# A change to a kernel

A Trainium2 kernel in Tile. Each change is traced through the code before it is run; then its result is given, and at the end why.

## The inputs

From the reference program:

~~~python
D_MODEL = 1024
BATCH = 1
SEQ = 512
DEPTH = 1
DEC_BATCH = 8
DEC_SEQ = 8
PAST_LEN = 4096
PAGE_SIZE = 128
N_META = 16
CHUNK = 64
CONV_W = 4
RMS_EPS = 1e-6
GDN_HEADS = 4
GDN_DK = 128
GDN_DV = 128
GDN_WIDTH = GDN_HEADS * GDN_DV
GDN_CONV_DIM = GDN_HEADS * (2 * GDN_DK + GDN_DV)
MLSTM_HEADS = 4
MLSTM_DK = 128
MLSTM_DV = 128
MLSTM_WIDTH = MLSTM_HEADS * MLSTM_DV
MLSTM_CONV_DIM = 2 * MLSTM_HEADS * MLSTM_DK
IN_SPLITS = (GDN_HEADS * GDN_DK, GDN_HEADS * GDN_DK, GDN_HEADS * GDN_DV, GDN_HEADS, GDN_HEADS, GDN_HEADS * GDN_DV,
             MLSTM_HEADS * MLSTM_DK, MLSTM_HEADS * MLSTM_DK, MLSTM_HEADS * MLSTM_DV, MLSTM_HEADS, MLSTM_HEADS, MLSTM_HEADS * MLSTM_DV,
             D_MODEL, D_MODEL)
N_IN = 2 * (GDN_HEADS * (2 * GDN_DK + 2 * GDN_DV + 2)) + 2 * D_MODEL
PEER_HEADS = 8
N_KEYS = 128
N_EXPERTS = N_KEYS * N_KEYS
PEER_TOPK = 16
PEER_DQ = 256
KEY_HALF = PEER_DQ // 2
PEER_BLOCK = 128
kernel_name = 'hybrid_gdn_mlstm_peer_step'
~~~

The reference program's inputs, by name, type and shape:

~~~text
x_prompt: float32 [1, 512, 1024]
x_sample: float32 [8, 8, 1024]
state_gdn_S: float32 [1, 8, 4, 128, 128]
state_gdn_conv: float32 [1, 8, 3, 1536]
state_mlstm_C: float32 [1, 8, 4, 128, 128]
state_mlstm_n: float32 [1, 8, 4, 128]
state_mlstm_m: float32 [1, 8, 4]
state_mlstm_conv: float32 [1, 8, 3, 1024]
meta_tokens: float32 [16, 1024]
norm_mix: float32 [1, 1024]
w_in: float32 [1, 1024, 6160]
conv_gdn: float32 [1, 4, 1536]
gdn_a_log: float32 [1, 4]
gdn_dt_bias: float32 [1, 4]
gdn_out_norm: float32 [1, 128]
conv_mlstm: float32 [1, 4, 1024]
mlstm_i_bias: float32 [1, 4]
mlstm_f_bias: float32 [1, 4]
mlstm_out_norm: float32 [1, 4, 128]
w_branch: float32 [1, 1024, 1024]
w_out: float32 [1, 1024, 1024]
norm_ffn: float32 [1, 1024]
peer_w_query: float32 [1, 1024, 2048]
peer_sub_keys: float32 [1, 8, 2, 128, 128]
peer_u: float32 [1, 16384, 1024]
peer_v: float32 [1, 16384, 1024]
norm_final: float32 [1024]
~~~

## The kernel

This version passes the check below. Parts that the changes do not touch are left out, as marked.

~~~python
# ... lines 1 to 3 stand in the diff
import concourse.tile as tile
from concourse import mybir
F32 = mybir.dt.float32
F32R = mybir.dt.float32r
BF = mybir.dt.bfloat16
F16 = mybir.dt.float16
I32 = mybir.dt.int32
U32 = mybir.dt.uint32
U8 = mybir.dt.uint8
AF = mybir.ActivationFunctionType
ALU = mybir.AluOpType
AX = mybir.AxisListType
PSUM = bass.MemoryType.PSUM
DRAM = bass.MemoryType.DRAM
P = 128
D = 1024
KC = D // P
NMETA = 16
LP = 528
NB, LS = 8, 8
T = LP + NB * LS
HT = T // 2
# ... lines 26 to 33 left out
NT = T - NMETA
PH = 8
NK = 128
TOPK = 16
SEG = [(256, NT - 256), (0, 256)]
NG = 128
ND = NT - NG
SEGD = [(0, ND)]
TBLK = [(t, min(P, ND - t)) for t in range(0, ND, P)]
GSC = 2.0 ** 15
TB = 16
TG = 8
NCAND = 8 * TOPK + 8
# ... lines 47 to 57 stand in the diff
    f = {}
    f["ident"] = np.eye(P)
    f["ones"] = np.ones((P, P))
    f["iota"] = np.broadcast_to(np.arange(P)[None, :], (P, P))
    f["maskp"] = np.where(s <= c, 0.0, NEG)
# ... lines 63 to 66 left out
    f["blks"] = ((s // LS == c // LS) & (s < 64) & (c < 64)) * 1.0
# ... lines 68 to 90 left out
PAR = {}
# ... lines 92 to 98 left out
class Net:
    def __init__(self, tc, I, O, dbg=None):
        self.tc, self.nc, self.I, self.O, self.dbg = tc, tc.nc, I, O, dbg or {}
        self.Sg = self.Cm = None
    def pool(self, name, bufs=1, **kw):
        return self.tc.tile_pool(name=name, bufs=bufs, **kw)
    def split(self, hi, lo, src, eng=None):
        self.last_hi = self.nc.scalar.activation(hi, src, AF.Copy)
        self.last_lo = (eng or self.nc.vector).tensor_sub(lo, src, hi.bitcast(F32))
    def mm3(self, out, wh, wl, xh, xl, start, stop):
        mm = self.nc.tensor.matmul
        mm(out, wh, xh, start=start, stop=False)
        mm(out, wh, xl, start=False, stop=False)
        self.last_mm = mm(out, wl, xh, start=False, stop=stop)
    def weights(self, src, n=KC, lo=None, pool=None):
        nc = self.nc
        raw = self.wraw.tile([P, n, P], F32, name="wr", tag="wr")
        self.last_raw = nc.sync.dma_start(raw, src)
        hi = self.whl.tile([P, n, P], F32R, name="wh", tag="wh")
        wl = self.whl.tile([P, n, P], F32R, name="wl", tag="wl")
        self.split(hi, wl, raw, lo)
        return hi, wl
    def rsqrt(self, v, work, tags=("rsq", "rst"), behind=None, **kw):
        nc = self.nc
        r = work.tile(list(v.shape), F32, name="rsq", tag=tags[0], **kw)
        t = work.tile(list(v.shape), F32, name="rst", tag=tags[1], **kw)
        root = nc.scalar.activation(r, v, AF.Sqrt)
        if behind is not None:
            self.after(root, behind)
        nc.vector.reciprocal(r, r)
        nc.vector.tensor_mul(t, r, r)
        nc.vector.tensor_mul(t, t, v)
        nc.vector.tensor_scalar(t, t, -0.5, 1.5, op0=ALU.mult, op1=ALU.add)
        nc.vector.tensor_mul(v, r, t)
    def rms_row(self, src, n, ps, pss, work):
        nc = self.nc
        row = ps.tile([1, 512], F32, name="rmsrow", tag="rmsbc")
# ... lines 136 to 140 left out
    def rms_add(self, row, src, k, work, bufs=2):
        nc = self.nc
        if k == 0:
            self.sqs = q = work.tile(list(src.shape), F32, name="rmssum", tag="rmssum", bufs=1)
        else:
            q = work.tile(list(src.shape), F32, name="rmssq", tag="rmssq", bufs=bufs)
        nc.scalar.activation(q, src, AF.Square)
        n = KC - 3
        if 0 < k <= n:
            nc.gpsimd.tensor_add(self.sqs, self.sqs, q)
        if k >= n:
            self.last_mm = nc.tensor.matmul(row, self.c("ones")[:, :1], q if k > n else self.sqs, start=k == n, stop=k == KC - 1)
    def rms_end(self, row, n, col, t, work):
# ... lines 154 to 156 left out
        rw = work.tile([1, n], F32, name="rmsrw", tag="rmsrw")
# ... lines 158 to 164 left out
        if nf < nb:
            nc.vector.memset(r, 1.0)
            w = n - nf * P
            nc.vector.tensor_scalar(r[:w, nf:], col[:w, nf:], 1.0 / D, EPS, op0=ALU.mult, op1=ALU.add)
        nc.vector.tensor_scalar(r[:, :nf], col[:, :nf], 1.0 / D, EPS, op0=ALU.mult, op1=ALU.add)
        self.rsqrt(r, work)
        for b in range(nb):
            w = min(P, n - b * P)
            nc.tensor.matmul(t[:, b * P:b * P + w], r[:w, b:b + 1].to_broadcast([w, P]), self.c("ident")[:w, :w],
                             start=True, stop=True)
        return t[:, :n]
    def c(self, name):
        o, w = CCOL[name]
        return self.cst0[:, o:o + w] if o < C0 else self.cst[:, o - C0:o - C0 + w]
# ... lines 179 to 181 left out
    def build(self):
        tc, nc, I, O = self.tc, self.nc, self.I, self.O
        self.right = ExitStack()
        with self.pool("const") as cp, self.pool("wraw", 3) as self.wraw, self.pool("whl", 2) as self.whl, \
                self.pool("spill", space=DRAM) as self.dp:
            self.cst0 = cp.tile([P, C0], F32, name="cst0")
# ... lines 188 to 200 stand in the diff
                self.gg = yp.tile([P, PH * TOPK], F32, name="gg")
                self.ga = yp.tile([P, PH * TOPK], F32, name="ga")
                with self.pool("x2") as xp:
# ... lines 204 to 213 stand in the diff
        self.xnl = [self.xp.tile([P, T], F32R, name=f"xnl{k}") for k in range(KC)]
        self.rb = self.xp.tile([P, T], F32, name="rb")
        with self.pool("nin", 1) as wp, self.pool("ninw", 3) as w2:
            one = wp.tile([P, 1], F32, name="one")
            nc.vector.memset(one, 1.0)
            nc.scalar.activation(one, one, AF.Copy)
            x = [wp.tile([P, T], F32, name=f"x{k}") for k in range(KC)]
            nc.scalar.dma_start(self.par0, I["par"][:, :PAR0])
            w0 = self.weights(I["w_in"][0])
            for k in range(KC):
                nc.sync.dma_start(x[k], I["xT"][:, k, :])
            for k in range(KC):
                g = self.p("norm_mix")[:, k:k + 1]
                nc.scalar.activation(self.xnh[k], x[k], AF.Copy, scale=g)
                nc.vector.scalar_tensor_tensor(self.xnl[k], x[k], g, self.xnh[k].bitcast(F32), op0=ALU.mult, op1=ALU.subtract)
            acc = [self.in_chunk(0, w0)]
            nc.sync.dma_start(self.cst0, I["cst"][:, :C0])
            nb = (T + P - 1) // P
            v = wp.tile([P, nb], F32, name="ss")
            nc.vector.memset(v, 1.0)
            for b in range(nb):
                n = min(P, T - b * P)
                t = w2.tile([P, D], F32, name="xt", tag="xt")
# ... lines 237 to 249 left out
                    nc.tensor.matmul(t[:, o:o + n], v[:n, b:b + 1].to_broadcast([n, P]), self.c("ident")[:n, :n], start=True, stop=True)
# ... lines 251 to 258 left out
    def in_chunk(self, i, w=None, o=0):
        wh, wl = w or self.weights(self.I["w_in"][i])
        ps = [self.pacc.tile([P, 512], F32, name=f"acc{j}", tag="acc") for j in range(2)]
        n = (T - o) // 2
        for k in range(KC):
            for j in range(2):
                sl = slice(o + j * n, o + (j + 1) * n)
                self.mm3(ps[j][:, :n], wh[:, k, :], wl[:, k, :], self.xnh[k][:, sl], self.xnl[k][:, sl], k == 0, k == KC - 1)
        return ps
    def conv_chunk(self, i, g, h, sq=None, ps=None):
        nc = self.nc
        ps = ps or self.in_chunk(i)
# ... lines 271 to 302 left out
    def load(self, g, bi, name, bufs=2):
# ... lines 304 to 309 left out
        cp, ps = self.colp, self.pmx
        w = cp.tile([P, KC, 16], F32, name="wsc")
        nc.sync.dma_start(w, self.I["w_sc"])
        wh = cp.tile([P, KC, 16], F32R, name="wsch")
        wl = cp.tile([P, KC, 16], F32R, name="wscl")
        self.split(wh, wl, w)
        row = cp.tile([16, T], F32, name="scrow", tag="rows", bufs=2)
# ... lines 317 to 322 left out
        pst = ps.tile([P, NBL, 16], F32, name="psc", tag="mx")
        for bi, (s0, n) in enumerate(BLK):
            nc.tensor.transpose(pst[:n, bi, :], row[:, s0:s0 + n], self.c("ident")[:16, :16])
# ... lines 326 to 328 left out
        for lo, hi, n in ((0, 1, 16), (1, 5, 128), (5, 6, 64)):
# ... lines 330 to 338 left out
        nc.scalar.activation(e, e, AF.Exp, scale=-1.0)
# ... lines 340 to 366 left out
        for lo, hi, n, tri, tot in ((0, 1, 16, "trip", "ones"), (1, 5, P, "trip", "ones"), (5, 6, 64, "tris", "blks")):
# ... lines 368 to 388 left out
        for dst, src in ((lf, gl[:, :, 4:8]), (li, logi)):
# ... lines 390 to 394 left out
                    nc.tensor.transpose(pr[:, o:o + n], src[:n, bi, :], self.c("ident")[:n, :n])
# ... lines 396 to 408 left out
            nc.tensor.transpose(pm[:, bi, :], m[:, s0:s0 + P], self.c("ident")[:H, :H])
# ... lines 410 to 412 left out
        for lo, hi, sel in ((0, 1, "selm"), (1, 5, "selp"), (5, 6, "sels")):
# ... lines 414 to 439 left out
        nc.scalar.activation(self.emx, mc, AF.Exp, scale=-1.0)
        rh = cp.tile([P, 3, H, NB], F32, name="rh")
        last = self.c("last64x8")[:64, None, :].to_broadcast([64, H, NB])
# ... lines 443 to 452 left out
        row = cp.tile([16, T], F32, name="catrow", tag="rows", bufs=2)
# ... lines 454 to 457 left out
                nc.tensor.transpose(pr[:, o:o + n], cat[:n, b0, :], self.c("ident")[:n, :n])
# ... lines 459 to 471 left out
            self.nc.tensor.transpose(t[:n, h, :], x4[:, h, sl], self.c("ident"))
        return t
    def ck(self, name, shape, bufs=2, dt=F32):
# ... lines 475 to 490 left out
        pt = self.pmx.tile([P, H, P], F32, name="pfin", tag="mx")
        for h in range(H):
            nc.tensor.transpose(pt[:, h, :n], on[:n, h, :], self.c("ident")[:n, :n])
# ... lines 494 to 498 left out
        mm = nc.tensor.matmul
        s0, n = BLK[bi]
        sl = slice(0, n)
        samp = bi == NBL - 1
        first = bi == 0
# ... lines 504 to 513 left out
        kb = self.bc(self.rowd, 4, bi, "kb")
# ... lines 515 to 521 left out
        X = self.ck("X", [P, H, P])
        idb = self.c("ident")[:n, None, :n].to_broadcast([n, H, n])
# ... lines 524 to 531 left out
            pz = self.pmx.tile([P, H, P], F32, name="pz", tag="mx")
# ... lines 533 to 540 left out
            py = self.pmx.tile([P, H, P], F32, name="py", tag="mx")
# ... lines 542 to 549 left out
        pt = self.tok(k4, sl, n)
# ... lines 551 to 555 left out
        pt = self.tok(v4, sl, n)
# ... lines 557 to 559 left out
            pw = self.pmx.tile([P, H, P], F32, name="pw", tag="mx")
# ... lines 561 to 644 left out
        mm = nc.tensor.matmul
        s0, n = BLK[bi]
        sl = slice(0, n)
        samp = bi == NBL - 1
        first = bi == 0
# ... lines 650 to 660 left out
        pt = self.tok(k4, sl, n)
        kw = self.ck("ke", [P, H, P])
        nc.vector.tensor_tensor(kw[:n], pt[:n], self.colb(self.wk_[:, bi, :], n), op=ALU.mult)
        pt = self.tok(v4, sl, n)
# ... lines 665 to 726 left out
        ps = self.in_chunk(i, o=o)
# ... lines 728 to 736 left out
    def mixers(self):
        tc, nc, I, O = self.tc, self.nc, self.I, self.O
        with self.pool("col") as self.colp, self.pool("wk") as self.wk, \
                self.pool("pacc", 4, space=PSUM) as self.pacc, self.pool("pmx", 4, space=PSUM) as self.pmx, ExitStack() as ck:
            acc = self.first_chunks()
# ... lines 742 to 776 left out
    def branches(self):
# ... lines 778 to 780 left out
        for c in range(KC):
            t = op.tile([P, NT], F32, name="oraw", tag="ld", bufs=3)
            nc.sync.dma_start(t, self.spo[c // H][:, c % H, NMETA:])
            oh.append(op.tile([P, NT], F32R, name=f"oh{c}"))
            ol.append(op.tile([P, NT], F32R, name=f"ol{c}"))
            self.split(oh[c], ol[c], t)
    def merge(self):
        tc, nc, I = self.tc, self.nc, self.I
        oh, ol = self.o
        with self.pool("mg") as mp, self.pool("mw", 2) as wp, \
                self.pool("mps", 4, space=PSUM) as ps, self.pool("mps2", 1, space=PSUM) as ps2, self.pool("mps3", 1, space=PSUM) as ps3:
            mh = [mp.tile([P, NT], F32R, name=f"mh{c}") for c in range(KC)]
            ml = [mp.tile([P, NT], F32R, name=f"ml{c}") for c in range(KC)]
            for d in range(KC):
                wh, wl = self.weights(I["w_br"][d])
                sg = []
                for g in range(2):
                    t = wp.tile([P, NT], F32, name=f"sg{g}", tag=f"sg{g}")
                    nc.sync.dma_start(t, self.spl[8 + 2 * g + d // H][:, d % H, NMETA:])
                    sg.append(t)
                for o, w in SEG:
                    pa = [ps.tile([P, 512], F32, name="pbr", tag="ps") for _ in range(2)]
                    for g in range(2):
                        for k in range(H):
                            self.mm3(pa[g][:, :w], wh[:, H * g + k, :], wl[:, H * g + k, :], oh[H * g + k][:, o:o + w],
                                     ol[H * g + k][:, o:o + w], k == 0, k == H - 1)
                    for g in range(2):
                        v = sg[g][:, o:o + w]
                        nc.vector.tensor_tensor(v, v, pa[g][:, :w], op=ALU.mult)
# ... lines 810 to 815 stand in the diff
                    nc.sync.dma_start(x[:, :w], I["xT"][:, e, NMETA + o:NMETA + o + w])
                    po = ps.tile([P, 512], F32, name="po", tag="ps")
                    wh, wl = self.weights(I["w_out"][e])
                    for k in range(KC):
# ... lines 820 to 825 stand in the diff
        for k in range(KC):
            t = wp.tile([P, w], F32, name="xnt", tag="xnt")
            nc.vector.scalar_tensor_tensor(t, self.y[k][:, o:o + w], self.p(gain)[:, k:k + 1], rs, op0=ALU.mult, op1=ALU.mult)
            sink(k, t)
    def ffn_sink(self, o, w, ps):
        nc = self.nc
        hold = {}
        def sink(k, t):
            self.split(self.x2h[k][:, o:o + w], self.x2l[k][:, o:o + w], t)
            if o + w == NT:
                for x, (dst, v) in enumerate(((self.xt, t[:, w - NG:]), (self.yt, self.y[k][:, ND:]))):
                    if k % 4 == 0:
                        hold[x] = ps.tile([P, 4, P], F32, name=f"xtp{x}", tag=f"xtp{x}")
                    nc.tensor.transpose(hold[x][:, k % 4, :], v, self.c("ident"))
                    if k % 4 == 3:
                        nc.scalar.activation(dst[:, (k - 3) * P:(k + 1) * P], hold[x].rearrange("p a b -> p (a b)"), AF.Copy)
        return sink
    def top16(self, src, n, sv, si, work):
        nc = self.nc
        nc.vector.max(sv[:n, 0:8], src)
        nc.vector.max_index(si[:n, 0:8], sv[:n, 0:8], src)
        t = work.tile([P, src.shape[-1]], F32, name="mr", tag=f"mr{src.shape[-1]}")
# ... lines 848 to 881 stand in the diff
                    for x, (b, t0, n) in enumerate(here):
                        nc.scalar.activation(sc[:n, x, :], pc[:n, x, :], AF.Copy)
                        self.top16(sc[:n, x, :], n, sv[:, b, c // 2, c % 2, :], si[:, b, c // 2, c % 2, :], wp)
                prev = None
                for c in range(2 * PH):
                    wh, wl = self.weights(I["w_q"][c], lo=nc.gpsimd)
                    q = wp.tile([P, 320], F32, name="qT", tag="qT")
                    pq = self.pz.tile([P, 512], F32, name="pq", tag="acc")
                    for k in range(KC):
                        self.mm3(pq[:, :w], wh[:, k, :], wl[:, k, :], self.x2h[k][:, o:o + w], self.x2l[k][:, o:o + w],
                                 k == 0, k == KC - 1)
                    nc.scalar.activation(q[:, :w], pq[:, :w], AF.Copy)
# ... lines 894 to 946 stand in the diff
        nc.vector.tensor_scalar(au[:n], ti[:n], 4, None, op0=ALU.logical_shift_right)
        nc.vector.tensor_scalar(bu[:n], ti[:n], 15, None, op0=ALU.bitwise_and)
        a, r, t = small("ra"), small("rb"), small("rt")
        nc.vector.tensor_copy(a[:n], au[:n])
        nc.vector.tensor_copy(r[:n], bu[:n])
# ... lines 952 to 965 stand in the diff
                nc.vector.tensor_add(e[:n, :, :w, :], e[:n, :, :w, :], e[:n, :, w:2 * w, :])
# ... lines 967 to 1027 stand in the diff
        self.gstep += 1
        run, r = divmod(s, GL)
        nrun = PH * TOPK // GL
# ... lines 1031 to 1136 stand in the diff
            for k in range(KC):
# ... lines 1138 to 1147 stand in the diff
    A = {}
    h = np.concatenate([f("meta_tokens"), f("x_prompt")[0], f("x_sample").reshape(NB * LS, D)], axis=0)
    A["x"] = h
    A["xT"] = h.T.reshape(KC, P, T).transpose(1, 0, 2)
# ... lines 1152 to 1155 left out
    qa, ka, va, a, b, za, qb, kb, vb, ib, fb, ob, ga, gb = (w[:, offs[i]:offs[i + 1]] for i in range(14))
    A["w_in"] = chunks(np.concatenate([qa, ka, va, qb, kb, vb, za, ob, ga, gb], axis=1))
    A["w_sc"] = np.concatenate([a, b, ib, fb], axis=1).reshape(KC, P, 16).transpose(1, 0, 2)
# ... lines 1159 to 1161 left out
    A["keys"] = f("peer_sub_keys")[0].transpose(3, 0, 1, 2).reshape(P, 2 * PH, NK)
    A["ur"] = f("peer_u")[0]
    A["u"] = f("peer_u")[0].reshape(NK, NK, KC, P).transpose(1, 3, 2, 0)
    A["v"] = f("peer_v")[0].reshape(NK, NK, KC, P).transpose(1, 0, 2, 3)
    par = np.zeros((P, NPAR), np.float32)
    def put(n, v):
        o, wd = PAR[n]
# ... lines 1169 to 1207 left out
def kernel(**inputs):
# ... lines 1209 to 1212 left out
    I = {k: nc.dram_tensor("in_" + k, v.shape, mybir.dt.from_np(v.dtype), kind="ExternalInput").ap() for k, v in arrays.items()}
    O = {k: nc.dram_tensor("out_" + k, v, F32, kind="ExternalOutput").ap() for k, v in OUTS.items()}
# ... lines 1215 to 1218 left out
~~~

## The check

Each version is built for the chip and then run in the instruction-level simulator with its race detector on. The run must end, and the outputs must be finite and agree with the reference within bounds. A version can fail by a data race, a semaphore race, a deadlock, NaN or inf, wrong values, a read of memory that it has not written, or a refusal by the build. The simulator fills memory that was never written with NaN and refuses most reads of bytes that still belong to an earlier tile. Tile gives a tile its slot at its first write; tiles of one tag take their slots in the order in which the code first writes them, while other ready work may be reordered; a deadlock over slots is found when the kernel is built. The race detector takes semaphore waits and drains, with what follows from them, as order. Queue order serves between TensorE's matmuls and transposes, except in the row-tile case below; on another engine it does not order a compute instruction's write after an earlier compute instruction's read, whatever the distance. It also counts as data races, when nothing orders them, two engines on one PSUM bank and 32-partition quadrant, reads included; two matmuls from different row tiles of one tiling mode into one bank and quadrant; and two Pool instructions in which different Q7 cores both read or both write the same 16 partitions, the cores being counted from each operand's start partition. A wait on an engine's compute instruction covers its earlier compute instructions. Most reads of SBUF or PSUM bytes last written under another tensor's name are refused, padding included.

## Change 1, to the kernel above

~~~diff
--- before.py
+++ after.py
@@ -1,3 +1,4 @@
+from collections import deque
 from contextlib import ExitStack
 import numpy as np
 import concourse.bass as bass
@@ -47,11 +48,13 @@
 JG = 8
 WB = 4
 KEEP = 16
-GJ0 = 10
-GJ1 = 5
 OLD = 11
-SEL0, SELJ, SLDJ, SCJ, SCL = 4, 7, 1, 2.4, 2
 GL = 16
+NP = NK // 2
+HALF = 4.7
+WL, MUL = 1.2, 1.1
+GU, GV = 1.3, 1.3
+GQ0, GQ1, GTAIL = 0.5, 2.0, 3
 def consts():
     s = np.arange(P)[:, None]
     c = np.arange(P)[None, :]
@@ -188,13 +191,13 @@
             self.par0 = cp.tile([P, PAR0], F32, name="par0")
             self.spl = [self.dp.tile([P, H, T], F32, name=f"spl{g}") for g in range(12)]
             self.spo = [self.dp.tile([P, H, T], F32, name=f"spo{g}") for g in range(2)]
+            self.yd = self.dp.tile([P, KC, ND], F32, name="yd")
             with self.pool("const1") as c1, self.pool("xn") as self.xp:
                 self.cst = c1.tile([P, CST.shape[1] - C0], F32, name="cst")
                 self.lvl = c1.tile([P, LVL.shape[1]], U8, name="lvl")
                 self.par = c1.tile([P, NPAR - PAR0], F32, name="par")
                 self.mixers()
             with self.pool("y") as yp:
-                self.y = [yp.tile([P, NT], F32, name=f"y{k}") for k in range(KC)]
                 self.xt = yp.tile([P, D], F32, name="xt")
                 self.yt = yp.tile([P, D], F32, name="yt")
                 self.gi = yp.tile([P, 2, PH * TOPK], I32, name="gi")
@@ -204,10 +207,23 @@
                     self.x2h = [xp.tile([P, NT], F32R, name=f"x2h{k}") for k in range(KC)]
                     self.x2l = [xp.tile([P, NT], F32R, name=f"x2l{k}") for k in range(KC)]
                     self.merge()
-                    self.gp, self.zp = (self.right.enter_context(self.pool(n, 3, side="right")) for n in ("gat", "gzp"))
-                    self.route()
+                    self.scored()
+                    self.first = len(nc.cur_bb.bb.instructions)
+                    self.hidden()
                 self.experts()
                 self.right.close()
+                self.in_order(self.first)
+    def in_order(self, first):
+        last = {}
+        for i in self.nc.cur_bb.bb.instructions[first:]:
+            e = i.engine
+            if e not in (mybir.EngineType.PE, mybir.EngineType.DVE, mybir.EngineType.Activation, mybir.EngineType.SP):
+                continue
+            if e in last:
+                self.tc.add_manual_dep(i, last[e].name,
+                                       mybir.DependencyInfo(mybir.DependencyClass.NoSync, mybir.DependencyReason.DATA),
+                                       reason="order")
+            last[e] = i
     def first_chunks(self):
         nc, I = self.nc, self.I
         self.xnh = [self.xp.tile([P, T], F32R, name=f"xnh{k}") for k in range(KC)]
@@ -810,6 +826,8 @@
                 nc.vector.tensor_add(sg[0], sg[0], sg[1])
                 self.split(mh[d], ml[d], sg[0])
             self.right.close()
+            yp = self.right.enter_context(self.pool("yacc", side="right"))
+            self.y = [yp.tile([P, NT], F32, name=f"y{k}") for k in range(KC)]
             for o, w in SEG:
                 for e in range(KC):
                     x = wp.tile([P, NT], F32, name="xr", tag="ld")
@@ -820,6 +838,9 @@
                         self.mm3(po[:, :w], wh[:, k, :], wl[:, k, :], mh[k][:, o:o + w], ml[k][:, o:o + w], k == 0, k == KC - 1)
                     nc.vector.tensor_tensor(self.y[e][:, o:o + w], x[:, :w], po[:, :w], op=ALU.add)
                 self.norm(o, w, "norm_ffn", self.ffn_sink(o, w, ps3), ps2, ps2, wp)
+            for k in range(KC):
+                nc.sync.dma_start(self.yd[:, k, :], self.y[k][:, :ND])
+            self.right.close()
     def norm(self, o, w, gain, sink, ps, ps1, wp):
         nc = self.nc
         rs = self.rms_row([v[:, o:o + w] for v in self.y], w, ps, ps1, wp)
@@ -848,34 +869,33 @@
         nc.vector.match_replace(t[:n], sv[:n, 0:8], src, NEG)
         nc.vector.max(sv[:n, 8:16], t[:n])
         nc.vector.max_index(si[:n, 8:16], sv[:n, 8:16], t[:n])
-    def route(self):
+    def scored(self):
         tc, nc, I = self.tc, self.nc, self.I
         mm = nc.tensor.matmul
-        self.wd = self.dp.tile([ND // TB, P, NK, TB], F32, name="wd")
-        self.gz = [self.dp.tile([P, ND], F32, name=f"gz{j}") for j in range(NK - KEEP)]
-        blks = [(ND, NG)] + TBLK
-        nblk = len(blks)
-        self.gstep = 0
-        self.dves, self.acts = [], []
-        with self.pool("acc", 4, space=PSUM) as self.pz, self.pool("rps", 4, space=PSUM) as ps, ExitStack() as tmp:
-            rp, wp = (tmp.enter_context(self.pool(n, b)) for n, b in (("rt", 1), ("rw", 2)))
-            keys = rp.tile([P, 2 * PH, NK], F32, name="keys")
+        self.blks = [(ND, NG)] + TBLK
+        nblk = len(self.blks)
+        self.tmp, self.psu = ExitStack(), ExitStack()
+        self.pz, self.ps = (self.psu.enter_context(self.pool(n, 4, space=PSUM)) for n in ("acc", "rps"))
+        rp = self.rp = self.tmp.enter_context(self.pool("rt", 1))
+        self.iob = rp.tile([P, NK], F16, name="iob")
+        nc.vector.tensor_copy(self.iob, self.c("iota"))
+        self.idb = rp.tile([P, P], BF, name="idb")
+        nc.vector.tensor_copy(self.idb, self.c("ident"))
+        self.io16 = rp.tile([P, TOPK, TOPK], BF, name="io16")
+        nc.vector.tensor_copy(self.io16, self.c("iota")[:, :TOPK, None].to_broadcast([P, TOPK, TOPK]))
+        self.sv = rp.tile([P, nblk, PH, 2, TOPK], F32, name="sv")
+        self.si = rp.tile([P, nblk, PH, 2, TOPK], U32, name="si")
+        self.ijg = rp.tile([P, 4, ND], F16, name="ijg")
+        sv, si = self.sv, self.si
+        self.up = self.right.enter_context(self.pool("uw", 4, side="right"))
+        self.raws, self.ws, self.zs, self.as_ = {}, {}, {}, {}
+        with self.pool("keys", 1) as kp, self.pool("qw", 2) as wp:
+            keys = kp.tile([P, 2 * PH, NK], F32, name="keys")
             nc.sync.dma_start(keys, I["keys"])
-            iob = rp.tile([P, NK], F16, name="iob")
-            nc.vector.tensor_copy(iob, self.c("iota"))
-            idb = rp.tile([P, P], BF, name="idb")
-            nc.vector.tensor_copy(idb, self.c("ident"))
-            io16 = rp.tile([P, TOPK, TOPK], BF, name="io16")
-            nc.vector.tensor_copy(io16, self.c("iota")[:, :TOPK, None].to_broadcast([P, TOPK, TOPK]))
-            sv = rp.tile([P, nblk, PH, 2, TOPK], F32, name="sv")
-            si = rp.tile([P, nblk, PH, 2, TOPK], U32, name="si")
-            iT = rp.tile([P, ND], F16, name="iT")
-            jT = rp.tile([P, ND], F16, name="jT")
-            gT = [rp.tile([P, ND], F16, name=f"g{x}T") for x in range(2)]
             for o, w in SEG:
-                here = [(b, t0, n) for b, (t0, n) in enumerate(blks) if o <= t0 < o + w]
+                here = [(b, t0, n) for b, (t0, n) in enumerate(self.blks) if o <= t0 < o + w]
                 def scores(c, q):
-                    pc = ps.tile([P, 3, NK], F32, name="psc", tag="ps")
+                    pc = self.ps.tile([P, 3, NK], F32, name="psc", tag="ps")
                     sc = wp.tile([P, 3, NK], F32, name="sc", tag="sc", bufs=12)
                     for x, (b, t0, n) in enumerate(here):
                         self.after(mm(pc[:n, x, :], q[:, t0 - o:t0 - o + n], keys[:, c, :], start=True, stop=True), self.last_mm)
@@ -894,53 +914,30 @@
                     if prev:
                         scores(*prev)
                     prev = (c, q)
+                if o == 0:
+                    for s in range(2):
+                        self.fetch(s)
+                        self.hi(s)
+                        self.lo(s)
                 scores(*prev)
-            todo, at = [], SEL0
-            for b, (t0, n) in enumerate(blks):
-                todo.append((at, self.select, (b, t0, n, sv, si, io16, wp)))
-                at += SELJ
-                if b:
-                    todo.append((at, self.selected, (iT, jT, gT, idb, wp, ps)))
-                    at += SLDJ
-                for tb in range(t0 // TB, (t0 + n) // TB if b else 0):
-                    todo.append((at, self.onehots, (tb, iob, iT, jT, gT, wp)))
-                    todo.append((at + SCL, self.scatter, (tb, wp, ps)))
-                    at += SCJ
-            self.pe_at = self.act_at = None
-            for j in range(NK):
-                if j == NK - KEEP:
-                    assert not todo
-                    tmp.close()
-                    self.kp, self.wp, self.ap = (self.right.enter_context(self.pool(n, b, side="right"))
-                                                 for n, b in (("keep", 1), ("wj", 2), ("ah", 3)))
-                    self.keep = [self.kp.tile([P, ND], F32, name=f"gz{i}") for i in range(j, NK)]
-                z = self.hidden(j, GJ0)
-                if j >= NK - JG:
-                    self.gates(j - NK + JG)
-                if j < NK - KEEP:
-                    nc.sync.dma_start(self.gz[j], z)
-                while todo and todo[0][0] <= j:
-                    _, f, a = todo.pop(0)
-                    f(*a)
-    def select(self, b, t0, n, sv, si, io16, wp):
-        nc = self.nc
+    def select(self, b):
+        nc, wp, sv, si = self.nc, self.wp, self.sv, self.si
+        t0, n = self.blks[b]
         s0, s1 = sv[:n, b, :, 0, :], sv[:n, b, :, 1, :]
         cd = wp.tile([P, PH, NCAND], F32, name="cand", tag="cand", bufs=1)
         nc.vector.tensor_tensor(cd[:n, :, :P].rearrange("p h (a b) -> p h a b", a=8),
                                 s0[:, :, :8, None].to_broadcast([n, PH, 8, TOPK]),
                                 s1[:, :, None, :].to_broadcast([n, PH, 8, TOPK]), op=ALU.add)
         nc.vector.tensor_tensor(cd[:n, :, P:], s0[:, :, 8:], s1[:, :, 0:1].to_broadcast([n, PH, 8]), op=ALU.add)
+        yield 1.5
         tv = wp.tile([P, PH, TOPK], F32, name="tv", tag="tv")
         ti = wp.tile([P, PH, TOPK], U32, name="ti", tag="ti")
         for h in range(PH):
             self.top16(cd[:n, h, :], n, tv[:, h, :], ti[:, h, :], wp)
+            yield 1.45
         g = wp.tile([P, PH, TOPK], F32, name="gate", tag="gate")
         nc.vector.tensor_tensor(g[:n], tv[:n], tv[:n, :, 0:1].to_broadcast([n, PH, TOPK]), op=ALU.subtract)
-        self.after(nc.scalar.activation(g[:n], g[:n], AF.Exp), self.act_at)
-        sm = wp.tile([P, PH], F32, name="gsum", tag="gsum")
-        nc.vector.tensor_reduce(sm[:n], g[:n], axis=AX.X, op=ALU.add)
-        nc.vector.reciprocal(sm[:n], sm[:n])
-        nc.vector.tensor_tensor(g[:n], g[:n], sm[:n, :, None].to_broadcast([n, PH, TOPK]), op=ALU.mult)
+        nc.scalar.activation(g[:n], g[:n], AF.Exp)
         def small(name, dt=BF):
             return wp.tile([P, PH, TOPK], dt, name=name, tag=name)
         au, bu = small("au", U32), small("bu", U32)
@@ -952,14 +949,17 @@
         nc.vector.scalar_tensor_tensor(t[:n], a[:n], 8.0, r[:n], op0=ALU.is_ge, op1=ALU.mult)
         nc.vector.tensor_add(a[:n], a[:n], t[:n])
         nc.vector.tensor_sub(r[:n], r[:n], t[:n])
+        yield 1.9
         out = []
         for x, rank in enumerate((a, r)):
             sb = small(f"sb{x}")
             nc.vector.tensor_copy(sb[:n], si[:n, b, :, x, :])
             e = wp.tile([P, PH, TOPK, TOPK], BF, name="eq", tag="eq", bufs=1)
             nc.vector.tensor_tensor(e[:n], rank[:n, :, None, :].to_broadcast([n, PH, TOPK, TOPK]),
-                                    io16[:n, None].to_broadcast([n, PH, TOPK, TOPK]), op=ALU.is_equal)
+                                    self.io16[:n, None].to_broadcast([n, PH, TOPK, TOPK]), op=ALU.is_equal)
+            yield 1.5
             nc.vector.tensor_tensor(e[:n], e[:n], sb[:n, :, :, None].to_broadcast([n, PH, TOPK, TOPK]), op=ALU.mult)
+            yield 2.3
             w = TOPK
             while w > 1:
                 w //= 2
@@ -967,61 +967,102 @@
             v = small(f"ix{x}")
             nc.vector.tensor_copy(v[:n], e[:n, :, 0, :])
             out.append(v.rearrange("p h k -> p (h k)"))
+            yield 1.8
+        sm = wp.tile([P, PH], F32, name="gsum", tag="gsum")
+        nc.vector.tensor_reduce(sm[:n], g[:n], axis=AX.X, op=ALU.add)
+        nc.vector.reciprocal(sm[:n], sm[:n])
+        nc.vector.tensor_tensor(g[:n], g[:n], sm[:n, :, None].to_broadcast([n, PH, TOPK]), op=ALU.mult)
         g = g.rearrange("p h k -> p (h k)")
         if b == 0:
             for x in range(2):
                 nc.vector.scalar_tensor_tensor(self.gi[:, x, :], out[x], float(NK), out[1 - x], op0=ALU.mult, op1=ALU.add)
             nc.vector.tensor_copy(self.gg, g)
-        self.sel = (t0, n, *out, g)
-    def selected(self, iT, jT, gT, idb, wp, ps):
-        nc = self.nc
-        t0, n, i, j, g = self.sel
-        for v, dst in ((i, iT), (j, jT)):
-            pt = ps.tile([P, P], BF, name="pti", tag="ps")
-            self.after(nc.tensor.transpose(pt[:, :n], v[:n], idb[:n, :n]), self.pe_at)
-            nc.vector.tensor_copy(dst[:, t0:t0 + n], pt[:, :n])
-        pt = ps.tile([P, P], F32, name="ptg", tag="ps")
-        self.after(nc.tensor.transpose(pt[:, :n], g[:n], self.c("ident")[:n, :n]), self.pe_at)
-        gs = wp.tile([P, P], F32, name="gs", tag="gs")
-        nc.vector.tensor_scalar(gs[:, :n], pt[:, :n], GSC, None, op0=ALU.mult)
+        self.sel[b] = (*out, g)
+        yield 1.0
+    def turned(self, b):
+        nc, ps = self.nc, self.ps
+        t0, n = self.blks[b]
+        i, j, g = self.sel[b]
+        pt = [ps.tile([P, P], BF, name="pti", tag="ps") for _ in range(2)]
+        for p, v in zip(pt, (i, j)):
+            nc.tensor.transpose(p[:, :n], v[:n], self.idb[:n, :n])
+        pg = ps.tile([P, P], F32, name="ptg", tag="ps")
+        nc.tensor.transpose(pg[:, :n], g[:n], self.c("ident")[:n, :n])
+        self.sel[b] = (*pt, pg)
+    def taken(self, b):
+        nc = self.nc
+        t0, n = self.blks[b]
+        i, j, g = self.sel[b]
+        sl = slice(t0, t0 + n)
+        for x, p in enumerate((i, j)):
+            nc.vector.tensor_copy(self.ijg[:, x, sl], p[:, :n])
+        gs = self.wp.tile([P, P], F32, name="gs", tag="gs")
+        nc.vector.tensor_scalar(gs[:, :n], g[:, :n], GSC, None, op0=ALU.mult)
+        nc.vector.tensor_copy(self.ijg[:, 2, sl], gs[:, :n])
+        nc.vector.tensor_sub(gs[:, :n], gs[:, :n], self.ijg[:, 2, sl])
+        nc.vector.tensor_copy(self.ijg[:, 3, sl], gs[:, :n])
+        self.spread(t0 // TG)
+        yield 1.3
+    def spread(self, q):
+        if q in self.rep:
+            return
+        r = self.rep[q] = self.wp.tile([P, 4, TG, 8], F16, name="rep8", tag="rep8")
+        self.nc.scalar.activation(r, self.ijg[:, :, q * TG:(q + 1) * TG, None].to_broadcast([P, 4, TG, 8]), AF.Copy)
+    def onehots(self, q, last):
+        nc = self.nc
+        N8, E8 = NK // 8, 8
+        if not last:
+            self.spread(q + 1)
+        r = self.rep[q]
+        io = self.iob.rearrange("p (n e) -> p n e", e=E8)[:, None].to_broadcast([P, TG, N8, E8])
+        oh = [self.wp.tile([P, TG, N8, E8], F16, name=f"oh{x}", tag=f"oh{x}") for x in range(4)]
+        def rb(x):
+            return r[:, x, :, None, :].to_broadcast([P, TG, N8, E8])
+        nc.vector.tensor_tensor(oh[0], io, rb(0), op=ALU.is_equal)
+        nc.vector.tensor_tensor(oh[1], io, rb(1), op=ALU.is_equal)
         for x in range(2):
-            d = gT[x][:, t0:t0 + n]
-            nc.vector.tensor_copy(d, gs[:, :n])
-            if x < 1:
-                nc.vector.tensor_sub(gs[:, :n], gs[:, :n], d)
-    def onehots(self, tb, iob, iT, jT, gT, wp):
-        nc = self.nc
-        N8, E8 = NK // 8, 8
-        self.oh = []
-        for tg in range(TB // TG):
-            t0 = tb * TB + tg * TG
-            r = wp.tile([P, 4, TG, E8], F16, name="rep8", tag="rep8")
-            for x, v in enumerate((iT, jT, *gT)):
-                nc.vector.tensor_copy(r[:, x], v[:, t0:t0 + TG, None].to_broadcast([P, TG, E8]))
-            io = iob.rearrange("p (n e) -> p n e", e=E8)[:, None].to_broadcast([P, TG, N8, E8])
-            oh = [wp.tile([P, TG, N8, E8], F16, name=f"oh{x}", tag=f"oh{x}") for x in range(4)]
-            def rb(x):
-                return r[:, x, :, None, :].to_broadcast([P, TG, N8, E8])
-            nc.vector.tensor_tensor(oh[0], io, rb(0), op=ALU.is_equal)
-            nc.vector.tensor_tensor(oh[1], io, rb(1), op=ALU.is_equal)
-            for x in range(2):
-                nc.vector.tensor_tensor(oh[2 + x], oh[1], rb(2 + x), op=ALU.mult)
-            self.oh.append(oh)
-    def scatter(self, tb, wp, ps):
-        nc = self.nc
-        st = wp.tile([P, NK, TB], F32, name="wst", tag="wst")
-        for tg, oh in enumerate(self.oh):
-            for t4 in range(TG // 4):
-                pw = ps.tile([P, 4, NK], F32, name="pw", tag="ps")
-                for u in range(4):
-                    t = t4 * 4 + u
-                    for x in range(2):
-                        self.after(nc.tensor.matmul(pw[:, u, :], oh[0][:, t], oh[2 + x][:, t], start=x == 0, stop=x == 1),
-                                   self.pe_at)
-                o = tg * TG + t4 * 4
-                ev = nc.scalar.activation(st[:, :, o:o + 4], pw.rearrange("p t j -> p j t"), AF.Copy, scale=1.0 / GSC)
-                self.after(ev, self.act_at)
-        nc.sync.dma_start(self.wd[tb], st)
+            nc.vector.tensor_tensor(oh[2 + x], oh[1], rb(2 + x), op=ALU.mult)
+        self.later(2, self.scatter, q, oh)
+        yield 2.75
+    def scatter(self, q, oh):
+        nc = self.nc
+        if q % 2 == 0:
+            self.st = self.wp.tile([P, NK, TB], F32, name="wst", tag="wst")
+        st = self.st
+        pws = []
+        for t4 in range(TG // 4):
+            pw = self.ps.tile([P, 4, NK], F32, name="pw", tag="ps")
+            for u in range(4):
+                t = t4 * 4 + u
+                for x in range(2):
+                    nc.tensor.matmul(pw[:, u, :], oh[0][:, t], oh[2 + x][:, t], start=x == 0, stop=x == 1)
+            pws.append(pw)
+        self.later(1, self.stored, q, st, pws)
+    def stored(self, q, st, pws):
+        nc = self.nc
+        for t4, pw in enumerate(pws):
+            o = q % 2 * TG + t4 * 4
+            nc.scalar.activation(st[:, :, o:o + 4], pw.rearrange("p t j -> p j t"), AF.Copy, scale=1.0 / GSC)
+        if q % 2:
+            nc.sync.dma_start(self.wd[q // 2], st)
+    def route(self):
+        nblk = len(self.blks)
+        def hot(b):
+            t0, n = self.blks[b]
+            q0, q1 = t0 // TG, (t0 + n) // TG
+            for q in range(q0, q1):
+                yield from self.onehots(q, q == q1 - 1)
+        yield from self.select(0)
+        self.gready = True
+        for b in range(1, nblk):
+            yield from self.select(b)
+            self.later(0, self.turned, b)
+            if b > 1:
+                yield from hot(b - 1)
+            else:
+                yield 8.0
+            yield from self.taken(b)
+        yield from hot(nblk - 1)
     def gather(self):
         nc = self.nc
         s = self.gstep
@@ -1031,106 +1072,192 @@
         seq = [("u", 0)] + [x for k in range(1, nrun) for x in (("u", k), ("v", k - 1))] + [("v", nrun - 1)]
         kind, k = seq[run]
         c = k * GL + r
+        sl = slice(k * GL, (k + 1) * GL)
         t = self.gp.tile([P, D], F32, name="gr", tag="gr")
         x = 0 if kind == "u" else 1
         src = self.I["v"].rearrange("j i k d -> (j i) (k d)") if x else self.I["ur"]
-        dma = nc.gpsimd.indirect_dma_start(out=t, out_offset=None, in_=src,
-                                           in_offset=bass.IndirectOffsetOnAxis(ap=self.gi[:, x, c:c + 1], axis=0))
+        nc.gpsimd.indirect_dma_start(out=t, out_offset=None, in_=src,
+                                     in_offset=bass.IndirectOffsetOnAxis(ap=self.gi[:, x, c:c + 1], axis=0))
         if kind == "u":
-            dve = nc.vector.scalar_tensor_tensor(t, t, 1.0, self.xt, op0=ALU.mult, op1=ALU.mult, accum_out=self.ga[:, c:c + 1])
+            nc.vector.scalar_tensor_tensor(t, t, 1.0, self.xt, op0=ALU.mult, op1=ALU.mult, accum_out=self.ga[:, c:c + 1])
             if r == GL - 1:
-                sl = slice(k * GL, (k + 1) * GL)
                 nc.scalar.activation(self.ga[:, sl], self.ga[:, sl], AF.Gelu)
-                nc.vector.tensor_mul(self.ga[:, sl], self.ga[:, sl], self.gg[:, sl])
-        else:
-            dve = nc.vector.scalar_tensor_tensor(self.yt, t, self.ga[:, c:c + 1], self.yt, op0=ALU.mult, op1=ALU.add)
-        self.dves.append(dve)
-        return dma
+            return GU
+        if r == 0:
+            nc.vector.tensor_mul(self.ga[:, sl], self.ga[:, sl], self.gg[:, sl])
+        nc.vector.scalar_tensor_tensor(self.yt, t, self.ga[:, c:c + 1], self.yt, op0=ALU.mult, op1=ALU.add)
+        return GV
     def gather_out(self):
         nc = self.nc
         t = self.gp.tile([P, D], F32, name="gr", tag="gr")
         v = self.gp.tile([P, 1], F32, name="gv", tag="gv", bufs=1)
         nc.vector.scalar_tensor_tensor(t, self.yt, 1.0, self.yt, op0=ALU.mult, op1=ALU.mult, accum_out=v)
         nc.vector.tensor_scalar(v, v, 1.0 / D, EPS, op0=ALU.mult, op1=ALU.add)
-        self.rsqrt(v, self.gp, behind=self.last_hi)
+        self.rsqrt(v, self.gp, bufs=1)
         nc.vector.scalar_tensor_tensor(t, self.yt, v, self.gf, op0=ALU.mult, op1=ALU.mult)
         nc.sync.dma_start(self.O["yg"], t)
     def after(self, ins, anchor):
         self.tc.add_manual_dep(ins.ins, anchor.ins.name,
                                mybir.DependencyInfo(mybir.DependencyClass.NoSync, mybir.DependencyReason.DATA), reason="order")
-    def paced(self, ins, u, n):
-        while self.gstep < min(1.0, (u + 1) / (n - GJ1)) * 2 * PH * TOPK:
-            self.after(self.gather(), ins)
-    def hidden(self, j, g0):
-        nc = self.nc
-        wh, wl = self.weights(self.I["u"][j], lo=nc.gpsimd)
-        if j >= g0:
-            self.paced(self.last_lo, j - g0, 2 * NK - g0)
-        z = self.zp.tile([P, ND], F32, name="gz", tag="gz") if j < NK - KEEP else self.keep[j - NK]
-        for o, w in SEGD:
-            p = self.pz.tile([P, 512], F32, name="pz", tag="acc")
-            for k in range(KC):
-                self.mm3(p[:, :w], wh[:, k, :], wl[:, k, :], self.x2h[k][:, o:o + w], self.x2l[k][:, o:o + w], k == 0, k == KC - 1)
-            self.act_at = nc.scalar.activation(z[:, o:o + w], p[:, :w], AF.Gelu)
-            self.acts.append(self.act_at)
-        self.pe_at = self.last_mm
-        return z
+    def later(self, halves, f, *a):
+        self.due.append((self.half + halves, f, a))
+    def run_due(self):
+        now = [x for x in self.due if x[0] <= self.half]
+        self.due = [x for x in self.due if x[0] > self.half]
+        for _, f, a in now:
+            f(*a)
+    def fill(self, us):
+        self.credit += us
+        while self.credit > 0:
+            if self.gready and self.gcred >= 1 and self.gstep < 2 * PH * TOPK:
+                self.gcred -= 1
+                self.credit -= self.gather()
+                continue
+            c = next(self.routing, None) if self.routing else None
+            if c is None:
+                self.routing = None
+                self.credit = min(self.credit, 0.0)
+                return
+            self.credit -= c
+    def fetch(self, s):
+        if s < 2 * NK:
+            raw = self.raws[s] = (self.wraw if s % 7 < 3 else self.whl).tile([P, KC, P], F32, name="wr", tag=("wr", "wr", "wr", "wh", "wh", "wl", "wl")[s % 7])
+            self.nc.sync.dma_start(raw, self.I["u"][s] if s < NK else self.I["v"][(s - NK - KEEP) % NK])
+    def fetchz(self, k):
+        if NP + KEEP // 2 <= k < 2 * NP:
+            z = self.zs[k] = self.zp.tile([P, 2, ND], F32, name="gz", tag="gz")
+            self.nc.sync.dma_start(z, self.gz[k - NP - KEEP // 2])
+    def hi(self, s):
+        if s < 2 * NK:
+            w = self.up.tile([P, KC, P], F32R, name="uh", tag="uh")
+            self.nc.scalar.activation(w, self.raws[s], AF.Copy)
+            self.ws[s] = [w, None]
+    def lo(self, s):
+        if s < 2 * NK:
+            w = self.ws[s][1] = self.up.tile([P, KC, P], F32R, name="ul", tag="ul")
+            self.nc.vector.tensor_sub(w, self.raws.pop(s), self.ws[s][0].bitcast(F32))
+    def hidden(self):
+        tc, nc, I = self.tc, self.nc, self.I
+        self.wd = self.dp.tile([ND // TB, P, NK, TB], F32, name="wd")
+        self.gz = [self.dp.tile([P, 2, ND], F32, name=f"gz{j}") for j in range(NP - KEEP // 2)]
+        self.gstep, self.gcred, self.gready = 0, 0.0, False
+        self.half, self.credit, self.due, self.sel, self.rep = 0, 0.0, [], {}, {}
+        self.gp, self.zp = (self.right.enter_context(self.pool(n, b, side="right")) for n, b in (("gat", 5), ("gzp", 3)))
+        self.wp = self.tmp.enter_context(self.pool("rw", 2))
+        self.routing = self.route()
+        for s in range(2, 7):
+            self.fetch(s)
+        todo = None
+        for k in range(NP):
+            if k == NP - KEEP // 2:
+                assert self.routing is None and not self.due
+                self.tmp.close()
+                self.kp, self.wjp, self.ap = (self.right.enter_context(self.pool(n, b, side="right"))
+                                              for n, b in (("keep", 1), ("wj", 2), ("ah", 2)))
+            kept = k >= NP - KEEP // 2
+            z = self.kp.tile([P, 2, ND], F32, name=f"gk{k}") if kept else self.zp.tile([P, 2, ND], F32, name="gz", tag="gz")
+            if kept:
+                self.zs[k + KEEP // 2] = z
+            for h in range(2):
+                self.half = 2 * k + h
+                p = self.pz.tile([P, 512], F32, name="pz", tag="acc")
+                wh, wl = self.ws.pop(self.half)
+                for c in range(KC):
+                    self.mm3(p[:, :ND], wh[:, c, :], wl[:, c, :], self.x2h[c][:, :ND], self.x2l[c][:, :ND], c == 0, c == KC - 1)
+                if todo:
+                    nc.scalar.activation(*todo, AF.Gelu)
+                    if h == 0 and not last_kept:
+                        nc.sync.dma_start(self.gz[k - 1], last_z)
+                todo = (z[:, h], p[:, :ND])
+                self.gcred += GQ0 if self.routing else GQ1
+                self.fetch(self.half + 7)
+                self.hi(self.half + 2)
+                self.run_due()
+                if k + 1 < NP or h:
+                    self.fill(HALF - WL)
+                else:
+                    self.prepare(NP)
+                self.lo(self.half + 2)
+                if h == 0:
+                    self.fetchz(k + 3)
+                self.gates(2 * k + h - NK + JG)
+            last_z, last_kept = z, kept
+        nc.scalar.activation(*todo, AF.Gelu)
+        self.psu.close()
     def gates(self, s):
+        if not 0 <= s < NK:
+            return
         g, p = divmod(s, JG)
-        if p == 0 and s < NK:
-            self.wj = self.wp.tile([P, ND // TB, JG, TB], F32, name="wj", tag="wj")
+        if p == 0:
+            self.wj.append(self.wjp.tile([P, ND // TB, JG, TB], F32, name="wj", tag="wj")) if g else None
+            if g == 0:
+                self.wj = [self.wjp.tile([P, ND // TB, JG, TB], F32, name="wj", tag="wj")]
         b, j = p * WB, (g * JG - KEEP) % NK
-        if b < ND // TB and s < NK:
-            self.after(self.nc.sync.dma_start(self.wj[:, b:b + WB].rearrange("p b j t -> p b (j t)"),
-                                              self.wd[b:b + WB, :, j:j + JG, :].rearrange("b p j t -> p b (j t)")), self.last_raw)
+        if b < ND // TB:
+            self.nc.sync.dma_start(self.wj[g][:, b:b + WB].rearrange("p b j t -> p b (j t)"),
+                                   self.wd[b:b + WB, :, j:j + JG, :].rearrange("b p j t -> p b (j t)"))
+    def prepare(self, k):
+        nc = self.nc
+        if k >= 2 * NP:
+            return
+        s = 2 * (k - NP)
+        z = self.zs.pop(k)
+        wj = self.wj[s // JG][:, :, s % JG:s % JG + 2, :].rearrange("p a j b -> p j a b")
+        zv = z.rearrange("p j (a b) -> p j a b", b=TB)
+        nc.vector.tensor_tensor(zv, zv, wj, op=ALU.mult)
+        ah = self.ap.tile([P, 2, ND], F32R, name="ah", tag="ah")
+        nc.scalar.activation(ah, z, AF.Copy)
+        self.fill(HALF - WL - MUL)
+        def rest():
+            al = self.ap.tile([P, 2, ND], F32R, name="al", tag="al")
+            nc.vector.tensor_sub(al, z, ah.bitcast(F32))
+            self.as_[k] = (ah, al)
+        self.later(1, rest)
     def experts(self):
         tc, nc, I = self.tc, self.nc, self.I
-        ap = self.ap
+        self.half += 1
+        self.run_due()
         with self.pool("ew", 1) as wp, self.pool("ey", 1, space=PSUM) as yps:
             py = [yps.tile([P, 512], F32, name=f"py{d}") for d in range(KC)]
             py = py[4:] + py[:4]
             self.gf = wp.tile([P, D], F32, name="gf")
-            nc.sync.dma_start(self.gf, I["gain"].to_broadcast([P, D]))
-            last = []
-            dve, act = self.dves[-3:], self.acts[-2:]
-            for s in range(NK):
-                j = (s - KEEP) % NK
-                if s % JG == 0:
-                    wj = self.wj
-                if s < KEEP:
-                    z = self.keep[s]
-                else:
-                    z = self.zp.tile([P, ND], F32, name="gz", tag="gz")
-                    nc.sync.dma_start(z, self.gz[j])
-                vh, vl = self.weights(I["v"][j], lo=nc.gpsimd)
-                self.gates(s + JG)
-                self.paced(self.last_lo, NK - GJ0 + s, 2 * NK - GJ0)
-                zv = z.rearrange("p (a b) -> p a b", b=TB)
-                mul = nc.vector.tensor_tensor(zv, zv, wj[:, :, j % JG, :], op=ALU.mult)
-                if s < 2:
-                    self.after(mul, dve[s])
-                ah = ap.tile([P, ND], F32R, name="ah", tag="ah")
-                al = ap.tile([P, ND], F32R, name="al", tag="al")
-                self.split(ah, al, z)
-                if s < 2:
-                    self.after(self.last_hi, act[s])
-                if s < NK - 2:
+            self.y = [wp.tile([P, ND], F32, name=f"yr{k}") for k in range(KC)]
+            rate = (2 * PH * TOPK - self.gstep) / (2 * (NP - GTAIL))
+            for k in range(NP, 2 * NP):
+                ah, al = self.as_.pop(k)
+                for h in range(2):
+                    self.half = 2 * k + h
+                    wh, wl = self.ws[self.half]
+                    if k < 2 * NP - 1:
+                        for d in range(KC):
+                            self.mm3(py[d][:, :ND], wh[:, d, :], wl[:, d, :], ah[:, h], al[:, h], self.half == NK, False)
+                    self.gcred += rate
+                    self.fetch(self.half + 7)
+                    self.hi(self.half + 2)
+                    if h == 0:
+                        self.fetchz(k + 3)
+                        self.prepare(k + 1)
+                    else:
+                        self.run_due()
+                        self.fill(HALF - WL - MUL)
+                    self.lo(self.half + 2)
+                    self.gates(self.half - NK + JG)
+                if k == NP + 4:
+                    nc.sync.dma_start(self.gf, I["gain"].to_broadcast([P, D]))
                     for d in range(KC):
-                        self.mm3(py[d][:, :ND], vh[:, d, :], vl[:, d, :], ah, al, s == 0, False)
-                else:
-                    last.append((vh, vl, ah, al))
+                        nc.sync.dma_start(self.y[d], self.yd[:, d, :])
+            while self.gstep < 2 * PH * TOPK:
+                self.gather()
             self.gather_out()
             row, col, t = py[0][:1, :ND], py[1], py[2]
             for d in range(KC + 2):
                 if d < KC:
-                    for x, (vh, vl, ah, al) in enumerate(last):
-                        self.mm3(py[d][:, :ND], vh[:, d, :], vl[:, d, :], ah, al, False, x == 1)
-                    v = self.y[d][:, :ND]
-                    nc.vector.tensor_add(v, v, py[d][:, :ND])
+                    for h in range(2):
+                        w = self.ws[2 * NK - 2 + h]
+                        self.mm3(py[d][:, :ND], w[0][:, d, :], w[1][:, d, :], ah[:, h], al[:, h], False, h == 1)
+                    nc.vector.tensor_add(self.y[d], self.y[d], py[d][:, :ND])
                 if d >= 2:
-                    mm = self.last_mm
-                    self.rms_add(row, self.y[d - 2][:, :ND], d - 2, wp, 3)
-                    self.after(self.last_mm, mm)
+                    self.rms_add(row, self.y[d - 2], d - 2, wp, 3)
             rs = self.rms_end(row, ND, col, t, wp)
             rb = wp.tile([P, ND], F32, name="rb")
             nc.scalar.activation(rb, rs, AF.Copy)
@@ -1138,10 +1265,10 @@
                 g = self.p("norm_final")[:, k:k + 1]
                 o = wp.tile([P, ND], F32, name="yo", bufs=KC)
                 if k in (2, 6):
-                    nc.scalar.activation(o, self.y[k][:, :ND], AF.Copy, scale=g)
+                    nc.scalar.activation(o, self.y[k], AF.Copy, scale=g)
                     nc.gpsimd.tensor_mul(o, o, rb)
                 else:
-                    nc.vector.scalar_tensor_tensor(o, self.y[k][:, :ND], g, rs, op0=ALU.mult, op1=ALU.mult)
+                    nc.vector.scalar_tensor_tensor(o, self.y[k], g, rs, op0=ALU.mult, op1=ALU.mult)
                 nc.sync.dma_start(self.O["y"][:, k, :], o)
 def layouts(x):
     f = lambda n: np.asarray(x[n])
~~~

### Trace

1. The diff, hunk by hunk.
 - Constants: pacing numbers replaced; `NP = 64`, `HALF`, `WL`, `MUL`, `GTAIL` added.
 - build: `yd` in DRAM replaces the long-lived `y`; `hidden` and `experts` are then chained by `in_order` on PE, DVE, ACT and SP.
 - merge: `y` moves to the right-side pool `yacc`, is stored to `yd`, and the pool closes.
 - scored: tables in `rt`, PSUM `acc` 4 and `rps` 4, weight pool `uw` 4 (`uh`, `ul`).
 - select, turned, taken, spread, onehots, scatter, stored, route: a generator, with `later` and `run_due` between halves.
 - gather: pacing cost returned.
 - fetch, fetchz, hi, lo: raw weights rotate over tags `wr` 3, `wh` 2, `wl` 2.
 - hidden: expert pairs, `z` is [P,2,ND]; pools `keep`, `wj` 2, `ah` 2.
 - gates, prepare: `wj` loaded from `wd`, the product, the split.
 - experts: pairs, `yr` reloaded from `yd`.

2. Sizes. T = 528 + 64 = 592, NT = 576, ND = 448. `ND // TB` = 28 token blocks, `blks` has 5 entries, `JG` = 8 and `WB` = 4. PSUM while routing is 4 + 4 = 8 banks, and `self.psu.close()` precedes the 8 banks of `ey`.

3. Does the raw rotation deadlock under the forced order? `fetch(self.half + 7)` reuses the slot of s = half. Its readers are `hi(half)` and `lo(half)`, issued two halves earlier. At half 0 it takes s = 7 after s = 0 was read in `scored`; at half 60, s = 67 takes s = 60's slot. At half 249 and later `s < 2 * NK` stops it. `hi(half + 2)` reuses the `uh` slot of half − 2, whose matmuls are already issued on PE. Neither waits on a later instruction.

4. `rps` slots: `turned(b)` holds 3 of 4 until `taken(b)`, which for b > 1 follows `hot(b - 1)`. Can `scatter`, which wants two `pw` tiles, lock up? The first takes the free slot. The second waits for `stored`'s first activation, one half later on ACT. Ahead of it in its own half there stand the GELU of a product already issued on PE and `hi` on a raw tile already fetched. With one `onehots` per half the first `pw` therefore gets evacuated, and the second follows. It is then slow, without a cycle.

5. `oh` slots: two per tag, with `scatter(q)` queued by `self.later(2, ...)`. Onehots q+2 may be issued in half x+1, ahead of `scatter(q)` at x+2. DVE then waits for PE's scatter, which stands behind the matmuls of half x+2; these need `lo(x + 2)`, issued at half x before the blocked work. Through these waits alone there is no cycle here either.

6. For b == 1, is `sel[1]` turned before `taken(1)` unpacks it? `yield 8.0` costs more than two fills of 3.5, so `run_due` in the next half executes `turned` first.

7. Space at the keep stage, in bytes per partition: wraw and whl 28,672; y pool 10,240; x2 36,864; uw 32,768; gat 20,480; gzp 10,752; keep 28,672; wj 28,672; ah 14,336. The sum is 211,456. To this come `cst0` (at least `ident`, `ones`, `iota`, 1,536) and `par0`, whose width is not printed. The Trainium skill gives about 208 KiB usable, 212,992 if taken exactly. The known parts reach that number, and `par0` and small tiles go past it by a little. The figure is approximate, and C0, PAR0 and any setting of the DMA scratch stand in left-out lines. A refusal for space is a real possibility but cannot be settled from the printed lines.

8. The gate weights: who writes `wj[0]` before `prepare(NP)` reads it? `gates(2 * k + h - NK + JG)` gives s = half − 120, and `b = p * WB`. Half 120 loads blocks 0..3, 121 loads 4..7, 122 loads 8..11, 123 loads 12..15, 124 loads 16..19, 125 loads 20..23 and 126 loads 24..27. At p = 7, b = 28 fails `b < ND // TB`.

9. When is it read? At k = 63, h = 0, half = 126, the branch `if k + 1 < NP or h:` is false, so `self.prepare(NP)` runs. It computes s = 0 and takes `self.wj[0][:, :, 0:2, :]`, that is, all 28 blocks. It issues `nc.vector.tensor_tensor(zv, zv, wj, op=ALU.mult)`. In the same half `self.gates(2 * k + h - NK + JG)` stands after `self.prepare(NP)`, `self.lo` and `self.fetchz`. The DMA for blocks 24..27 is therefore written in the program after the multiply that reads them.

10. Could Tile turn the two round? Dependencies follow the written order: the DMA becomes a write after a read and waits for the multiply. Of the loads of `wj[0]`, the multiply waits only on the six earlier ones. `self.later` defers only `rest`, not the product, so no line brings the seventh load forward.

11. Is it only the first group? Middle trip: `prepare(k + 1)` with k = 67 runs at half 134 with s = 8, group 1. Gates through half 133 gave s = 13, p = 5, so blocks 24..27 are again missing, and `gates(14)` follows. Last group: k + 1 = 124 at half 246, s = 120; gates have reached s = 125, p = 5. The fault meets the first pair of every group.

12. What do those bytes hold? `self.wj` is a fresh tile in a pool opened after `self.tmp.close()`. Blocks 24..27 have not been written under its name: they are unwritten or hold an earlier tile's bytes. The simulator refuses such a read, or finds NaN fill.

13. The other reads. `zs[64]` is the kept tile of k = 56, with its GELU done. `wj` group 2 is first written at half 136, after `prepare(67)` at half 132. `fetchz(75)` reuses the slot of 72, read earlier by `rest`. The `ah` slot of k − 1 is freed by matmuls issued before `prepare(k + 1)`. These hold.

14. Forecast: if the build finds room, the multiply at half 126 is expected to read blocks 24..27 of `wj[0]` before any write, on every schedule. A refusal for space would come earlier, but rests on an approximate limit and unseen widths, so it ranks second.

Verdict before the run: it reads memory that it has not written, or goes out of bounds (chance of passing: 4 in 100).

### Result

The version was refused by the build.

~~~text
ValueError: Not enough space for pool "ah" with 14 kb per partition, max_allocated=0 in MemoryType.SB. There was 13.65625 kb per partition left
  Pool allocated at kernel.py:1155
  line 1343, in kernel: Net(tc, I, O).build()
  line 188, in build: with self.pool("const") as cp, self.pool("wraw", 3) as self.wraw, self.pool("whl", 2) as self.whl, \
~~~

## Trying a fix

Step 7 reached this fault. The message wants 14 kb for `ah` and finds 13.65625, so 352 bytes are missing; `gat` at five bufs tips it over. The later pool `ew` needs about 43,700 bytes against some 36,500, through `yr` beside eight `yo`. Steps 8 to 11 found the late `gates`.

~~~diff
--- before.py
+++ after.py
@@ -876,5 +876,5 @@
         nblk = len(self.blks)
         self.tmp, self.psu = ExitStack(), ExitStack()
-        self.pz, self.ps = (self.psu.enter_context(self.pool(n, 4, space=PSUM)) for n in ("acc", "rps"))
+        self.pz, self.ps = (self.psu.enter_context(self.pool(n, b, space=PSUM)) for n, b in (("acc", 3), ("rps", 5)))
         rp = self.rp = self.tmp.enter_context(self.pool("rt", 1))
         self.iob = rp.tile([P, NK], F16, name="iob")
@@ -1143,5 +1143,5 @@
         self.gstep, self.gcred, self.gready = 0, 0.0, False
         self.half, self.credit, self.due, self.sel, self.rep = 0, 0.0, [], {}, {}
-        self.gp, self.zp = (self.right.enter_context(self.pool(n, b, side="right")) for n, b in (("gat", 5), ("gzp", 3)))
+        self.gp, self.zp = (self.right.enter_context(self.pool(n, b, side="right")) for n, b in (("gat", 4), ("gzp", 3)))
         self.wp = self.tmp.enter_context(self.pool("rw", 2))
         self.routing = self.route()
@@ -1174,4 +1174,5 @@
                 self.hi(self.half + 2)
                 self.run_due()
+                self.gates(2 * k + h - NK + JG)
                 if k + 1 < NP or h:
                     self.fill(HALF - WL)
@@ -1181,5 +1182,4 @@
                 if h == 0:
                     self.fetchz(k + 3)
-                self.gates(2 * k + h - NK + JG)
             last_z, last_kept = z, kept
         nc.scalar.activation(*todo, AF.Gelu)
@@ -1235,4 +1235,5 @@
                     self.fetch(self.half + 7)
                     self.hi(self.half + 2)
+                    self.gates(self.half - NK + JG)
                     if h == 0:
                         self.fetchz(k + 3)
@@ -1242,5 +1243,4 @@
                         self.fill(HALF - WL - MUL)
                     self.lo(self.half + 2)
-                    self.gates(self.half - NK + JG)
                 if k == NP + 4:
                     nc.sync.dma_start(self.gf, I["gain"].to_broadcast([P, D]))
@@ -1264,5 +1264,5 @@
             for k in range(KC):
                 g = self.p("norm_final")[:, k:k + 1]
-                o = wp.tile([P, ND], F32, name="yo", bufs=KC)
+                o = wp.tile([P, ND], F32, name="yo", bufs=4)
                 if k in (2, 6):
                     nc.scalar.activation(o, self.y[k], AF.Copy, scale=g)
~~~

`gat` gives back 4,096 bytes, leaving 3,744 beside `ah`; four `yo` bring `ew` to about 36,500 of 40,600. The moved `gates` puts blocks 24..27 before each product. With four `rps` slots, three held by `turned`, a half with two `onehots` could close a cycle: `spread`, `onehots`, `scatter`, `stored`. Five slots leave room for both `pw`; three `acc` slots still cover the products. Left-out tiles and the long forced order remain risks. Chance of passing: 66 in 100.

The patched version passed the check.

The run confirms that the smaller pools fit; on a chip the patched version was not run. For the check it cures the refusal. It gives up one `gat` slot, four `yo` slots and one `acc` slot. No run tested the `yo`, PSUM or `gates` hunks alone: the printed tiles of `ew` with eight `yo` come to 43,520 bytes against 40,608 free after the `gat` cut, left-out lines 154 to 164 can only add to that, and the cycle against which `rps` grew to five slots was never shown. The extra `rps` slot may not be needed.

## Why change 1 failed

The rule is the builder's space limit: all pools live at one point must fit together, and the Trainium skill gives about 208 KiB usable per partition. The point that the message reports is where `keep`, `wj` and `ah` open after `self.tmp.close()`, with `x2` still live. The later pool `ew`, which opens after `x2` has closed, would have gone over by more. The kernel before the change held the same 28,672 bytes of `keep` there. It had no `uw` and smaller `gat`, `gzp` and `ah`, but held `y`; its total, small tiles aside, was 31,488 bytes lower.

On a chip. The build refuses this version, so no program exists and nothing reaches a chip.

The trace in hindsight. Step 7 added the sum correctly to 211,456 with `ah`, then let it go: "cannot be settled from the printed lines". It had itself said that the known parts reach the limit and that `par0` and small tiles go past it, yet it let the approximate limit and the left-out lines outweigh that. With the 1,536 bytes of `cst0` that it named, the sum is 212,992, the about 208 KiB it quoted, so nothing was spare. Any positive width refuses the pool. `self.par0` is a real tile, and `gather_out` puts `gv`, `rsq` and `rst` into `gat`, which step 7's 20,480 for five `gr` slots omits. Step 14 then ranked the refusal second, although it comes before any read. The trace also added up only the keep stage and missed `ew`, whose printed tiles need 43,520 bytes where about 36,500 were left.

Steps 8 to 11 rest on a sound reading of the order: in the failing version `prepare(NP)` at half 126 precedes the load of blocks 24..27. The patched version does not have this fault: in the same half its `gates` call stands before the product. What the failing version would have done there is not run.

To carry over. When a change adds or enlarges SBUF pools that are live together, add every live pool in bytes at each point where a large pool opens; if the known part already equals the limit, any further tile with a tag of its own, however narrow, means a refusal.
